# A change to a kernel

A Trainium2 kernel in raw Bass. Each change is traced through the code before it is run; then its result is given, and at the end why.

## The inputs

From the reference program:

~~~python
D_MODEL = 2048
BATCH = 1
SEQ = 512
DEPTH = 1
DEC_BATCH = 8
DEC_SEQ = 1
PAST_LEN = 2048
PAGE_SIZE = 128
N_HEADS = 16
N_KV_HEADS = 2
HEAD_DIM = 64
GROUP = N_HEADS // N_KV_HEADS
ATTN_WIDTH = N_HEADS * HEAD_DIM
KV_WIDTH = N_KV_HEADS * HEAD_DIM
WINDOW = 128
BLOCK = WINDOW
ROPE_THETA = 10000.0
CONV_WIDTH = D_MODEL // 2
CONV_K = 3
D_FF = 5632
PLE_DIM = 256
RMS_EPS = 1e-6
IN_COLS = ATTN_WIDTH + 2 * KV_WIDTH + 3 * CONV_WIDTH + 2 * D_MODEL
kernel_name = "hybrid_swa_sink_shortconv_convffn_step"
_drawn_inputs = setup_inputs
def setup_inputs(seed: int = 0) -> dict:
    key = jax.random.key(seed)
    ks = jax.random.split(key, 26)
    f32 = jnp.float32
    def nrm(k, shape, scale=1.0):
        return jax.random.normal(k, shape, f32) * scale
    def gain(k):
        return 1.0 + 0.05 * jax.random.normal(k, (DEPTH, D_MODEL), f32)
    return {
        "x_prompt": nrm(ks[0], (BATCH, SEQ, D_MODEL)),
        "x_sample": nrm(ks[1], (DEC_BATCH, DEC_SEQ, D_MODEL)),
        "state_attn_k": nrm(ks[2], (DEPTH, DEC_BATCH, WINDOW, N_KV_HEADS, HEAD_DIM)),
        "state_attn_v": nrm(ks[3], (DEPTH, DEC_BATCH, WINDOW, N_KV_HEADS, HEAD_DIM)),
        "state_conv": nrm(ks[4], (DEPTH, DEC_BATCH, CONV_K - 1, CONV_WIDTH)),
        "state_ffn_conv": nrm(ks[5], (DEPTH, DEC_BATCH, CONV_K - 1, D_FF)),
        "p_prompt": nrm(ks[6], (DEPTH, BATCH, SEQ, PLE_DIM)),
        "p_sample": nrm(ks[7], (DEPTH, DEC_BATCH, DEC_SEQ, PLE_DIM)),
        "norm_mix_pre": gain(ks[8]),
        "norm_mix_post": gain(ks[9]),
        "norm_ffn_pre": gain(ks[10]),
        "norm_ffn_post": gain(ks[11]),
        "w_in": nrm(ks[12], (DEPTH, D_MODEL, IN_COLS), D_MODEL ** -0.5),
        "attn_sinks": nrm(ks[13], (DEPTH, N_HEADS), 0.5),
        "conv_w": nrm(ks[14], (DEPTH, CONV_K, CONV_WIDTH), CONV_K ** -0.5),
        "w_attn_branch": nrm(ks[15], (DEPTH, ATTN_WIDTH, D_MODEL), ATTN_WIDTH ** -0.5),
        "w_conv_branch": nrm(ks[16], (DEPTH, CONV_WIDTH, D_MODEL), CONV_WIDTH ** -0.5),
        "b_gate": nrm(ks[17], (DEPTH, 2, D_MODEL), 0.02),
        "w_o": nrm(ks[18], (DEPTH, D_MODEL, D_MODEL), D_MODEL ** -0.5),
        "w_ffn_up": nrm(ks[19], (DEPTH, D_MODEL, 2 * D_FF), D_MODEL ** -0.5),
        "ffn_conv_w": nrm(ks[20], (DEPTH, CONV_K, D_FF), CONV_K ** -0.5),
        "ffn_conv_b": nrm(ks[21], (DEPTH, D_FF), 0.02),
        "w_ffn_down": nrm(ks[22], (DEPTH, D_FF, D_MODEL), D_FF ** -0.5),
        "w_ple": nrm(ks[23], (DEPTH, PLE_DIM, D_MODEL), PLE_DIM ** -0.5),
        "w_ple_gate": nrm(ks[24], (DEPTH, D_MODEL, D_MODEL), D_MODEL ** -0.5),
    }
def setup_inputs(seed=0):
    import zlib
    import numpy as np
    out = dict(_drawn_inputs(seed))
    spreads = {}
    factors = {'attn_sinks': 8.0, 'b_gate': 8.0, 'ffn_conv_b': 5.062}
    for name, (base, spread) in spreads.items():
        noise = np.random.default_rng([zlib.crc32(name.encode()), seed]).standard_normal(out[name].shape)
        drawn = base * np.exp(spread * noise) if base else spread * noise
        out[name] = __import__('jax').numpy.asarray(drawn.astype(out[name].dtype))
    for name, factor in factors.items():
        out[name] = (out[name] * factor).astype(out[name].dtype)
    return out
~~~

## The kernel

This version passes the check below. Parts that the changes do not touch are left out, as marked.

~~~python
from contextlib import ExitStack
import concourse.bass as bass
from concourse import mybir
import numpy as np
P = 128
D = 2048
KD = D // P
TP, TS = 512, 8
T = TP + TS
HALF = T // 2
HD, NH, NKV, GRP = 64, 16, 2, 8
KA = NH * HD // P
# ... lines 13 to 15 left out
KP = PLE // P
# ... lines 17 to 20 left out
KH = 8
U_Q, U_CONV, U_SIG = 2, 6, 18
U_O, N_O = 32, KD // 2
U_UP = U_O + KD // 2
U_DOWN = U_UP + KF
DOWN_NK = (8, 8, 6)
U_GATE = U_DOWN + 8 * 3
U_END = U_GATE + KD // 2
SETS = ((0, U_O, 8), (U_O, 8, 8), (U_UP, KF, 8),
        (U_DOWN, 8, 8), (U_DOWN + 8, 8, 8), (U_DOWN + 16, 8, 6), (U_GATE, 8, 8))
NBR = 2 * KD
PLAIN = (0, U_UP, U_GATE)
BR_H = 14 * U_O
PLE_H = 14 * U_UP + 2 * NBR
NPH = 8
R_BR = U_O + 1
R_PLE = R_BR + NBR // 4 + KD // 2
NR = R_PLE + 1 + U_END - U_UP
# ... lines 39 to 45 left out
STORING = [u for u in range(U_O) if kind(u) in "qgB"]
def stores_before(u):
    return sum(w < u and w % 2 == u % 2 for w in STORING)
def h_of(u, j, h=0):
    return 14 * u + 2 * j + h + (2 * NBR if u >= U_O else 0) + (NPH if u >= U_UP else 0)
def r_of(u):
    return u + 1 + (NBR // 4 if u >= U_O else 0) + (1 if u >= U_UP else 0)
# ... lines 53 to 60 left out
def build(nc, sstream, x_in, p_in, chan_in, sinkp_in, sinks_in, cstate_in, fstate_in,
# ... lines 62 to 65 left out
    with ExitStack() as ctx:
# ... lines 67 to 87 left out
        s_one = sub("s_one", [P, KH * P])
# ... lines 89 to 188 left out
        def scratch(name, shape):
            return nc.dram_tensor(name, shape, f32, kind="Internal").ap()
        q_scr = scratch("q_scr", [P, KA, T])
        a_scr = scratch("a_scr", [P, KA, T])
        b_scr = scratch("b_scr", [P, KA, T])
        g_scr = scratch("g_scr", [KD, P, 2, T])
        x_scr = scratch("x_scr", [P, KD, T])
        x2_scr = scratch("x2_scr", [P, KD, T])
        ple_scr = scratch("ple_scr", [P, KD, T])
        f_scr = scratch("f_scr", [2, P, KF, HALF])
        pair = [ctx.enter_context(nc.psum_tensor(f"pair{i}", [P, 2, 512], f32)) for i in range(4)]
        bank = [pair[2][:, 0, :], pair[2][:, 1, :], pair[3][:, 0, :], pair[3][:, 1, :]]
        def both(i):
            return pair[i][:, :, 0:HALF]
        def two(ap):
            return ap.rearrange("p (h t) -> p h t", h=2)
        def set_of(u):
            return max(s for s, (u0, _, _) in enumerate(SETS) if u >= u0)
        def is_first(u):
            return u == SETS[set_of(u)][0]
        def is_last(u):
            return u == U_END - 1 or is_first(u + 1)
        def nk_of(u):
            return SETS[set_of(u)][2]
        def is_second(u):
            return u > 0 and is_first(u - 1)
        def earlier(u, s=None):
            return sum(p <= (u if s is None else SETS[s][0]) for p in PLAIN)
        def in_fp32(u, j):
# ... lines 218 to 223 stand in the diff
        BR_S = len(SPLIT)
        SPLIT += [("br", m, h) for m in range(NBR) for h in range(2)]
        SPLIT += split_of(range(U_O, U_UP))
        PLE_S = len(SPLIT)
        SPLIT += [("ple", i, 0) for i in range(NPH)]
        SPLIT += split_of(range(U_UP, U_END))
        place = {x: n for n, x in enumerate(SPLIT)}
        def s_of(u, j, h=0):
            return place[u, j, h]
        def used_by(n):
            u, j, h = SPLIT[n]
            if u == "br":
                return BR_H + 2 * j + h
            return PLE_H + j if u == "ple" else h_of(u, j, h)
        def split_src(n):
            u, j, h = SPLIT[n]
            if u == "br":
                r, q = R_BR + j // 4, j % 4
                return r, q, s_raw[r % 2][q][:, h * 4 * P:(h + 1) * 4 * P]
            if u == "ple":
                r, q = R_PLE, j // 2
                return r, q, s_raw[r % 2][q][:, (j % 2) * 4 * P:(j % 2 + 1) * 4 * P]
            return r_of(u), {0: 0, 3: 1, 6: 3}.get(j), w_src(u, j, h)
        def w_src(u, j, h):
            raw = s_raw[r_of(u) % 2]
            src = (raw[0], s_one, raw[0], raw[1], raw[2], raw[1], raw[3])[j]
            n = nk_of(u) // 2 * P
            return src[:, h * n:(h + 1) * n]
        def x_tile(k):
# ... lines 253 to 269 left out
        def slot_free(eng, s, j):
            if s == 1:
                eng.wait_ge(v_used, BR_H + 2 * NBR)
            elif s:
                before = HOLDS[s - 1].index(HOLDS[s][j])
                eng.wait_ge(v_used, h_of(SETS[s][0] - 1, before, 1) + 1)
        def sem(name):
            return ctx.enter_context(nc.semaphore(name))
# ... lines 278 to 312 left out
        ss_prob = sem("ss_prob")
        ss_turned = sem("ss_turned")
        ss_copied = sem("ss_copied")
        ss_out = sem("ss_out")
        as_rdy = sem("as_rdy")
        as_stored = sem("as_stored")
        z_rdy = sem("z_rdy")
        cv_tap = sem("cv_tap")
        cv_rdy = sem("cv_rdy")
        b_rdy = sem("b_rdy")
        gate_rdy = sem("gate_rdy")
        mask_ready = [sem(f"mask_ready{i}") for i in range(2)]
        q_in = [sem(f"q_in{i}") for i in range(2)]
        sc_ready = sem("sc_ready")
        m_ready = sem("m_ready")
        e_ready = sem("e_ready")
        prob_ready = sem("prob_ready")
        pT_ready = sem("pT_ready")
        pT_out = sem("pT_out")
        pv_ready = sem("pv_ready")
        a_rdy = sem("a_rdy")
        a_stored = [sem(f"a_stored{i}") for i in range(2)]
        br_in = [sem(f"br_in{i}") for i in range(4)]
        br_hi_rdy = sem("br_hi_rdy")
        br_rdy = sem("br_rdy")
        g_rd = [sem(f"g_rd{i}") for i in range(2)]
        br_free = sem("br_free")
        merged_ready = sem("merged_ready")
        sq_h_rdy = sem("sq_h_rdy")
# ... lines 342 to 347 stand in the diff
        v_hi_rdy = sem("v_hi_rdy")
        v_lo_rdy = sem("v_lo_rdy")
        v_used = sem("v_used")
        t1_done = sem("t1_done")
        t2_done = sem("t2_done")
        t3_done = sem("t3_done")
        t4_done = sem("t4_done")
        o_hi_rdy = sem("o_hi_rdy")
        o_rdy = sem("o_rdy")
        r1_out = sem("r1_out")
        r2_out = sem("r2_out")
        r5_out = sem("r5_out")
        c11_out = sem("c11_out")
        c12_out = sem("c12_out")
        c21_out = sem("c21_out")
        c22_out = sem("c22_out")
        x_ld = [sem(f"x_ld{i}") for i in range(4)]
        xu_rdy = sem("xu_rdy")
        xn_rdy = sem("xn_rdy")
        x_stored = [sem(f"x_stored{i}") for i in range(4)]
        h2_rdy = sem("h2_rdy")
        p_split_hi = sem("p_split_hi")
        p_split = sem("p_split")
        ple_done = sem("ple_done")
        ple_free = sem("ple_free")
        ple_stored = [sem(f"ple_stored{i}") for i in range(4)]
        conv_tap = sem("conv_tap")
        conv_step = sem("conv_step")
        fconv_ready = sem("fconv_ready")
# ... lines 377 to 392 left out
        def _(sp):
            def load(r, parts=(2, 0, 1, 3)):
                nk = DOWN_NK[2] if r_of(U_DOWN + 16) <= r < r_of(U_GATE) else KH
                for q in parts:
                    if r - 2 == 0:
                        sp.wait_ge(kv_used, (8, 16, 8, 16)[q])
                    elif R_BR <= r - 2 < R_BR + NBR // 4:
                        sp.wait_ge(v_lo_rdy, s_of("br", 4 * (r - 2 - R_BR) + q, 1) + 1)
                    elif r - 2 == R_PLE:
                        sp.wait_ge(v_lo_rdy, PLE_S + 2 * q + 2)
                    elif r >= 2:
                        w, j = unit_of(r - 2), (5, 5, 4, 6)[q]
                        if w in PLAIN:
                            sp.wait_ge(v_used, h_of(w, 0) + (6, 14, 6, 14)[q])
                        elif in_fp32(w, j):
                            sp.wait_ge(v_used, h_of(w, j, 1) + 1)
                        else:
                            sp.wait_ge(v_lo_rdy, s_of(w, j, 1) + 1)
                    sp.dma_start(s_raw[r % 2][q][:, 0:nk * P], sstream[r, q, :, 0:nk * P])\
                      .then_inc(s_rdy[r % 2][q], 16)
            def kv_piece(q, a, b, done):
                c = slice(a % KH * P, (a % KH + b - a) * P)
                sp.dma_start(s_raw[0][q][:, c], sstream[0, q, :, c]).then_inc(done, 16)
            for i, (a, b) in enumerate(X_PARTS):
                sp.dma_start(x_raw[:, a:b, :], x_in[:, a:b, :]).then_inc(x_part[i], 16)
                for q in (a // KH, 2 + a // KH):
                    if i == 0:
                        kv_piece(q, 0, 2, kv_first)
                    elif i > 1:
# ... lines 422 to 432 left out
            def h_store(u):
# ... lines 434 to 438 left out
                elif kind(u) == "B":
# ... lines 440 to 454 left out
            for u in range(U_O - 1):
                h_store(u - 1)
                load(r_of(u) + 2)
            u = U_O - 1
# ... lines 459 to 461 left out
            sp.wait_ge(v_used, h_of(u, 1, 1) + 1)
# ... lines 463 to 466 left out
            load(r_of(u) + 2)
            h_store(u)
            sp.wait_ge(v_used, h_of(u, 6, 1) + 1)
            for i in range(2):
                sp.wait_ge(a_stored[i], 16 * 8)
                sp.wait_ge(h_stored[i], 16 * stores_before(U_O + i))
# ... lines 473 to 480 left out
            def product_done(u, j):
                sp.wait_ge(v_used, h_of(u, j, 1) + 1)
# ... lines 483 to 497 left out
            def f_store(t):
                sp.wait_ge(c21_out, U_UP + t + 1)
# ... lines 500 to 504 left out
            for u in range(U_O, U_O + 7):
                load(r_of(u) + 2)
            u = U_UP - 1
# ... lines 508 to 510 left out
            load(r_of(u) + 2, (2,))
            x_piece(u, x_in, 2, "21")
            load(r_of(u) + 2, (0, 1))
            x_piece(u, x_in, 3, "A")
            load(r_of(u) + 2, (3,))
# ... lines 516 to 527 left out
            load(r_of(U_UP) + 1)
# ... lines 529 to 532 left out
            for t in range(KF):
                u = U_UP + t
                if t:
                    f_store(t - 1)
                if t < KF - 1:
                    load(r_of(u) + 2)
# ... lines 539 to 543 left out
            load(r_of(u) + 2)
# ... lines 545 to 548 left out
            for c in range(3):
                for i in range(8):
                    u = U_DOWN + 8 * c + i
                    if i < 7:
                        load(r_of(u) + 2)
# ... lines 554 to 561 left out
                load(r_of(u) + 2)
            def gate_in(i):
                if i == 0:
                    sp.wait_ge(v_used, h_of(U_GATE - 1, 6, 1) + 1)
                if i == 1:
                    sp.wait_ge(v_used, h_of(U_GATE + 1, 5, 1) + 1)
# ... lines 568 to 592 left out
            load(r_of(U_GATE) + 2)
# ... lines 594 to 596 left out
            for i in range(1, 8):
                u = U_GATE + i
                if u + 2 < U_END:
                    load(r_of(u) + 2)
# ... lines 601 to 609 left out
        def _(pe):
# ... lines 611 to 740 left out
            def banks_free(s, u, j, parity):
                copies = 1 - earlier(u, s)
# ... lines 743 to 756 left out
                if isinstance(u, int) and u - 1 in PLAIN and j in (0, 3):
                    pe.wait_ge(c11_out if j == 0 else c22_out, u)
            def plain_unit(s):
                u, _, nk = SETS[s]
                r = r_of(u)
                if u:
                    for e in (c11_out, c12_out, c22_out, c21_out):
                        pe.wait_ge(e, u)
                for k in range(nk * 2):
                    pe.wait_ge((h_rdy, None, h2_rdy, None, None, None, xn_rdy)[s],
                               (KD if s == S_GATE else 0) + k + 1)
                    for n, outs in enumerate((((0, 1), (1, 1)), ((0, 0), (1, 0)))):
                        q = 2 * n + k // KH
                        if k % KH == 0:
                            pe.wait_ge(s_rdy[r % 2][q], 16 * (r // 2 + 1))
                        for h in range(2):
                            src = (y_sb[:, k, h * HALF:(h + 1) * HALF] if s == S_GATE
                                   else x_half(k, h))
                            a, b = outs[h]
                            mm = pe.matmul(pair[a][:, b, 0:HALF],
                                           s_raw[r % 2][q][:, k % KH * P:(k % KH + 1) * P], src,
                                           start=k == 0, stop=k == nk * 2 - 1, skip_group_check=True)
                    if k >= 2:
                        mm.then_inc(v_used, 1)
            def raw_product(s, u, j, parity):
                nk = SETS[s][2]
                kh, r = nk // 2, r_of(u)
                need = 16 * (r // 2 + 1)
                if True:
                    banks_free(s, u, j, parity)
                    out = bank_of(j, parity)
                    src = raw_of(s, j)
# ... lines 789 to 796 stand in the diff
                                       2 * s + h + 1)
                        elif 3 <= s <= 5:
                            pe.wait_ge(f_in[{0: 0, 3: 2, 5: 3}[j]], 16 * (s - 2))
                        w = w_src(u, j, h)
                        for kk in range(kh):
                            k = h * kh + kk
                            if s == 1 and is_first(u) and j in (0, 3, 5):
                                pe.wait_ge(merged_ready, (k if j == 0 else KH + k) + 1)
                            mm = pe.matmul(out, w[:, kk * P:kk * P + P], src[:, k, :],
                                           start=j in (0, 1, 3) and k == 0, stop=k == nk - 1,
                                           skip_group_check=True)
                        mm.then_inc(v_used, 1)
            def first_unit(s):
                if SETS[s][0] in PLAIN:
                    plain_unit(s)
                    return
                for j in range(7):
                    raw_product(s, SETS[s][0], j, 0)
            def second_unit(s):
                for j in range(7):
                    raw_product(s, SETS[s][0] + 1, j, 1)
            def unit(s, u, parity, also={}):
                u0, _, nk = SETS[s]
                kh = nk // 2
                late = s_of(u0 + 2, 0) - 14 * (u0 + 2)
                if -1 in also:
                    also[-1]()
                for j in range(7):
                    banks_free(s, u, j, parity)
                    out = bank_of(j, parity)
                    hi, lo = o_hi[j], lo_of(s, j)
                    for h in range(2):
                        pe.wait_ge(o_rdy, 14 * s + 2 * low_order(s).index(j) + h + 1)
                        pe.wait_ge(v_lo_rdy, 14 * u + (2 * j + h + late + 1))
# ... lines 831 to 838 left out
                        mm.then_inc(v_used, 1)
# ... lines 840 to 854 left out
            def ple_tile(t):
# ... lines 856 to 858 left out
                if t == 1:
                    pe.wait_ge(c11_out, U_UP)
                    pe.wait_ge(c12_out, U_UP)
                if t == 2:
                    pe.wait_ge(c21_out, U_UP)
# ... lines 864 to 866 left out
                if t % 2 == 0:
                    pe.wait_ge(v_lo_rdy, PLE_S + i + 1)
# ... lines 869 to 875 left out
                mm.then_inc(v_used if t % 2 else ple_done, 1)
            first_unit(0)
            second_unit(0)
            for u in range(2, U_O):
                unit(0, u, u % 2, between(u))
            def branch_step(m, p, n):
                if isinstance(m, int) and m == 0:
                    pe.wait_ge(m_ready, 16)
                elif isinstance(m, int) and m == 1:
# ... lines 885 to 889 left out
                for h in range(2):
                    pe.wait_ge(v_lo_rdy, 2 * m + (BR_S + h + 1))
# ... lines 892 to 903 left out
                    mm.then_inc(v_used, 1)
# ... lines 905 to 939 left out
        def _(act):
            def warm(func, n):
                nc.scalar.activation(table_out[:, n:n + 1], chan[:, 0:1], func)
            def root(n):
                act.wait_ge(inv_ready, n + 1)
                src = nv_a if n == 0 else nv_s
                nc.scalar.activation(rstd[:, :], src[:, :], ACT.Sqrt).then_inc(rstd_ready, 1)
            act.dma_start(chan[:, :], chan_in).then_inc(chan_ready, 16)
            act.wait_ge(pool_set, 1)
            nc.scalar.activation(table_out[:, 6:7], ones[:, 0:1], ACT.Square)
            act.wait_ge(chan_ready, 16)
            for i, (a, b) in enumerate(X_PARTS):
                act.wait_ge(x_part[i], 16 if i < 2 or b % KH == 0 else 48)
                for k in range(a, b):
                    nc.scalar.activation(x_tile(k), two(x_raw[:, k, :]), ACT.Copy,
                                         scale=chan[:, C_MIXPRE + k:C_MIXPRE + k + 1]).then_inc(x_rdy, 1)
                    if k >= 2:
                        act.wait_ge(sq_added, max(k - 2, 1))
                    nc.scalar.activation(sq_a[k % 2][:, :], x_raw[:, k, :], ACT.Square)\
                      .then_inc(sq_ready, 1)
            warm(ACT.Sqrt, 0)
            root(0)
            bias = chan[:, C_BGATE:C_BGATE + 2 * KD]
            nc.scalar.activation(bias, bias, ACT.Copy, scale=0.5).then_inc(bias_half, 1)
            warm(ACT.Exp, 1)
            def v_high(n):
                if n >= len(SPLIT):
                    return
                if n >= 4:
# ... lines 969 to 976 stand in the diff
                nc.scalar.activation(v_hi[:, n % 4, 0:width], src, ACT.Copy,
                                     scale=0.5 if u == "br" else 1.0).then_inc(v_hi_rdy, 1)
            def o_high(s, j):
                u0 = SETS[s][0]
                if s == 1 and j <= 4:
                    act.wait_ge(v_used, BR_H + (NBR if j < 4 else 2 * NBR))
                elif s == 2 and j == 0:
                    act.wait_ge(v_used, PLE_H + NPH)
                elif s:
                    act.wait_ge(v_used, h_of(u0 - 1, j, 1) + 1)
                if s == 2 and 1 <= j <= 4:
                    act.wait_ge(ple_stored[j - 1], 16)
                if s == 2 and j == 5:
                    act.wait_ge(sum_ready, 3)
                if s == S_GATE and j == 6:
                    act.wait_ge(y_stored[0], 32)
                for h in range(2):
                    if j in (1, 2, 4, 6):
                        act.wait_ge({1: t1_done, 2: t2_done, 4: t3_done, 6: t4_done}[j], 2 * s + h + 1)
                    elif 3 <= s <= 5:
                        act.wait_ge(f_in[{0: 0, 3: 2, 5: 3}[j]], 16 * (s - 2))
                    else:
                        act.wait_ge((h_rdy, merged_ready, h2_rdy, None, None, None, xn_rdy)[s],
                                    (KD if s == S_GATE else 0) + (4 * h + 4 if j == 0 else KH + 4 * h + 4))
                    nc.scalar.activation(o_hi[j][:, halves(s, h), :], raw_of(s, j)[:, halves(s, h), :],
                                         ACT.Copy).then_inc(o_hi_rdy, 1)
            def copied(u, j, dst, done):
                act.wait_ge(v_used, h_of(u, j, 1) + 1)
                a, b = ((0, u % 2), (1, 1), (0, u % 2))[j]
# ... lines 1006 to 1020 left out
            def plain_unit(s, d11, d12, d22, d21):
# ... lines 1022 to 1024 left out
                act.wait_ge(v_used, h_of(u, 6, 1) + 1)
                for dst, (a, b), done in ((d11, (0, 1), c11_out), (d12, (1, 1), c12_out),
                                          (d22, (1, 0), c22_out), (d21, (0, 0), c21_out)):
                    if dst is not None:
                        nc.scalar.activation(dst, pair[a][:, b, 0:HALF], ACT.Copy).then_inc(done, 1)
            def second_unit(s, evac):
                u = SETS[s][0] + 1
                nxt = s_of(u + 1, 0)
                for i in range(14):
                    evac(u, i)
                    if u - 1 in PLAIN and i == 1:
                        o_high(s, 5)
                    if u - 1 in PLAIN and u < U_GATE and i == 3:
# ... lines 1038 to 1040 left out
            def unit(u, evac, ahead=14):
                n = s_of(u, 0)
                for i in range(14):
                    if (u, i // 2, i % 2) in place and s_of(u, i // 2, i % 2) + 4 < n + ahead:
                        v_high(s_of(u, i // 2, i % 2) + 4)
# ... lines 1046 to 1048 left out
            def by(s, evac, first=None, last=14):
                u0, n, _ = SETS[s]
                if u0 not in PLAIN:
                    first_unit(s, first or evac)
                second_unit(s, evac)
                for u in range(u0 + 2, u0 + n):
                    unit(u, evac, 16 if u == U_O - 1 else 18 if u == U_UP - 1 else 14 if u == u0 + n - 1 else 18)
            def sq_count(u, m):
                return 4 * (u - U_O) + m if u < U_UP else 1 + 4 * N_O + 4 * (u - U_DOWN - 16) + m
            def y_square(u, m):
# ... lines 1059 to 1061 left out
                i = (u - U_O) if u < U_UP else (u - U_DOWN - 16)
                act.wait_ge((c11_out, c22_out, c12_out, c21_out)[m], u + 1)
                t, half = ((0, 0), (1, 1), (0, 1), (1, 0))[m]
                nc.scalar.activation(sq_h[:, (n if u < U_UP else n + 1) % 2, :],
                                     y_sb[:, 2 * i + t, half * HALF:(half + 1) * HALF],
                                     ACT.Square).then_inc(sq_h_rdy, 1)
            def y_evac(squares, copies):
                def evac(u, i):
                    n = (u - U_O) if u < U_UP else (u - U_DOWN) % 8
# ... lines 1071 to 1073 left out
                    if copies and i == (0 if is_first(u) else 1):
# ... lines 1075 to 1079 left out
                    if squares:
# ... lines 1081 to 1084 left out
                        if i == 0 and not is_first(u):
                            y_square(u - 1, 2)
                        if i == 2 and not is_first(u):
# ... lines 1088 to 1093 left out
            def wo_evac(u, i):
                y_evac(True, True)(u, i)
                if u == U_UP - 1 and i == 7:
# ... lines 1097 to 1148 left out
            def h_evac(u, i):
# ... lines 1150 to 1153 left out
                if i == (0 if is_first(u) else 1):
# ... lines 1155 to 1186 left out
            def br_high(n, k):
                act.wait_ge(br_in[k // 2], 16 * n + 16)
                if n:
                    act.wait_ge(v_used, h_of(U_O - 1, 6, 1) + 1)
                nc.scalar.activation(br_hi[n][:, k, :], br_raw[n][:, k, :], ACT.Copy)\
                  .then_inc(br_hi_rdy, 1)
            for k in range(KA):
                if k == 0:
                    act.wait_ge(v_used, h_of(U_O - 1, 3, 1) + 1)
# ... lines 1196 to 1198 left out
            sigmoid_g(U_O - 1, 0)
            sigmoid_g(U_O - 1, 1)
# ... lines 1201 to 1208 left out
            y_square(U_UP - 1, 2)
            y_square(U_UP - 1, 3)
            def ple_evac(t):
                if t % 2 == 0:
                    act.wait_ge(ple_done, t // 2 + 1)
                else:
                    act.wait_ge(v_used, PLE_H + t // 2 + 1)
                if t < 4:
                    act.wait_ge(v_used, h_of(U_UP - 1, 6, 1) + 1)
                nc.scalar.activation(two(ple_sb[:, t, :]), both((3, 1, 0)[t % 3]), ACT.Copy)\
                  .then_inc(ple_free, 1)
            def square_x(n):
# ... lines 1221 to 1223 left out
                if n == 0:
                    act.wait_ge(v_used, h_of(U_UP - 1, 5, 1) + 1)
# ... lines 1226 to 1253 left out
            def tap(t):
                u = U_UP + t
# ... lines 1256 to 1259 left out
            def up_evac(u, i):
                t = u - U_UP
# ... lines 1262 to 1265 left out
                if i == (0 if is_first(u) else 1):
# ... lines 1267 to 1303 left out
            def gate_evac(u, i):
# ... lines 1305 to 1311 left out
                if i == (0 if is_first(u) else 1):
# ... lines 1313 to 1325 left out
            act.wait_ge(v_used, h_of(U_GATE - 1, 6, 1) + 1)
# ... lines 1327 to 1329 left out
            sigmoid(U_END - 1, 0)
            sigmoid(U_END - 1, 1)
        @block.vector
        def _(dve):
# ... lines 1334 to 1341 left out
            def invert(n):
# ... lines 1343 to 1346 left out
                st.done(dve.tensor_scalar(two(dst[:, :]), both(2 if n else 1), 1.0 / D, EPS,
                                          ALU.mult, ALU.add))
                st.wait()
                dve.reciprocal(dst[:, :], dst[:, :]).then_inc(inv_ready, 1)
            for k in range(1, KD):
                dve.wait_ge(sq_ready, k + 1)
                if k == 1:
                    ins = dve.tensor_tensor(sqacc1[:, :], sq_a[0][:, :], sq_a[1][:, :], ALU.add)
                else:
                    dve.wait_ge(sq_added, k - 1)
                    ins = dve.tensor_tensor(sqacc1[:, :], sqacc1[:, :], sq_a[k % 2][:, :], ALU.add)
# ... lines 1358 to 1362 left out
            def states():
                dve.wait_ge(tab_ready, 16 * 8)
                for nb, wcol, state, dst in ((KA, C_CONVW, cst_sb, cs_s), (KF, C_FCONVW, fst_sb, fs_s)):
# ... lines 1366 to 1373 left out
                    dve.tensor_tensor(dst[:, 0:nb, :], dst[:, 0:nb, :], cst_tmp[:, 0:nb, :],
                                      ALU.add).then_inc(state_done, 1)
# ... lines 1376 to 1391 left out
            def turn_q(r):
# ... lines 1393 to 1396 left out
                dve.tensor_tensor(dst, src, rope_s[:, :], ALU.add).then_inc(rope_done, 1)
# ... lines 1398 to 1411 left out
            def sample_max():
# ... lines 1413 to 1424 left out
                dve.tensor_scalar(sm[:, 1, :], sm[:, 0, :], -1.0, sinks[0:SR, :], ALU.mult, ALU.add)\
# ... lines 1426 to 1428 left out
            def sample_prob():
                dve.wait_ge(ss_exp, 2)
                st.done(dve.tensor_reduce(sm[:, 3, :], ss_sb[:, :, :], AX.X, ALU.add))
                st.wait()
                st.done(dve.tensor_tensor(sm[:, 3, :], sm[:, 3, :], sm[:, 2, :], ALU.add))
# ... lines 1434 to 1448 left out
            def masked(n, g):
# ... lines 1450 to 1454 left out
                for v in range(2):
                    h = 2 * g + v
                    ins = dve.tensor_tensor_reduce(
                        s_sb[:, h, :], bank[g][:, v * 256:(v + 1) * 256], mask_blk[:, :],
                        SCALE, -3.0e38, ALU.add, ALU.max, small[:, 0, h:h + 1])
# ... lines 1460 to 1470 left out
            def probabilities(n):
                dve.wait_ge(e_ready, n + 1)
                st.done(dve.tensor_tensor(small[:, 3, 0:4], small[:, 3, 0:4], small[:, 4, 0:4],
                                          ALU.add))
# ... lines 1475 to 1490 left out
            def conv_tap1(m, n):
# ... lines 1492 to 1495 left out
                st.done(dve.scalar_tensor_tensor(out=c[:, 1:TP], in0=z[:, 0:TP - 1], scalar=conv_w(1, j),
                                                 in1=c[:, 1:TP], op0=ALU.mult, op1=ALU.add))
                st.done(dve.scalar_tensor_tensor(out=c[:, TP:T], in0=z[:, TP:T], scalar=conv_w(2, j),
                                                 in1=cs_s[:, j, :], op0=ALU.mult, op1=ALU.add))
                dve.tensor_copy(ctail[:, j, :], z[:, TP - 2:T])
            def conv_tap0(m, n):
# ... lines 1502 to 1504 left out
                dve.scalar_tensor_tensor(out=c[:, 2:TP], in0=z[:, 0:TP - 2], scalar=conv_w(0, j),
                                         in1=c[:, 2:TP], op0=ALU.mult, op1=ALU.add).then_inc(cv_rdy, 1)
# ... lines 1507 to 1513 left out
            def br_low(n, k):
                dve.wait_ge(br_hi_rdy, KA * n + k + 1)
                dve.tensor_tensor(br_lo[n][:, k, :], br_raw[n][:, k, :],
                                  br_hi[n][:, k, :].bitcast(f32), ALU.subtract).then_inc(br_rdy, 1)
            def v_low(n):
                if n >= len(SPLIT):
                    return
                dve.wait_ge(v_hi_rdy, n + 1)
                src = split_src(n)[2]
                width = src.shape[1]
                high = v_hi[:, n % 4, 0:width].bitcast(f32)
                if SPLIT[n][0] == "br":
                    ins = dve.scalar_tensor_tensor(out=v_lo[:, n % 4, 0:width], in0=src, scalar=0.5,
                                                   in1=high, op0=ALU.mult, op1=ALU.subtract)
                else:
                    ins = dve.tensor_tensor(v_lo[:, n % 4, 0:width], src, high, ALU.subtract)
                ins.then_inc(v_lo_rdy, 1)
            def quarter(u, q, h):
                n = nk_of(u) // 2 * P
                return s_raw[r_of(u) % 2][q][:, h * n:(h + 1) * n]
            def loaded(u, *qs):
                for q in qs:
                    dve.wait_ge(s_rdy[r_of(u) % 2][q], 16 * (r_of(u) // 2 + 1))
            def s1(u, h):
                if u >= U_END:
                    return
                loaded(u, 2, 3)
                if u:
                    last = h if nk_of(u) == nk_of(u - 1) else 1
                    if is_second(u - 1) or is_first(u - 1) and u - 1 not in PLAIN:
# ... lines 1544 to 1549 stand in the diff
                if u >= U_END:
                    return
                loaded(u, 0)
                dve.tensor_tensor(quarter(u, 2, h), quarter(u, 0, h), quarter(u, 2, h), ALU.subtract)\
                   .then_inc(s3_done, 1)
            def s2(u, h):
                if u >= U_END:
# ... lines 1557 to 1563 stand in the diff
                loaded(u, 1)
                if in_fp32(u, 3):
                    dve.wait_ge(v_used, h_of(u, 3, h) + 1)
                dve.wait_ge(s2_done, 2 * (u - earlier(u)) + h + 1)
                dve.tensor_tensor(quarter(u, 1, h), quarter(u, 1, h), quarter(u, 0, h), ALU.subtract)\
                   .then_inc(s4_done, 1)
            def pieces(s, *ns):
                if 3 <= s <= 5:
                    for n in ns:
                        dve.wait_ge(f_in[n], 16 * (s - 2))
            def rows_done(u, k):
                dve.wait_ge(v_used, h_of(u, 0) + max(k - 1, 1))
            def t1(s, h):
                pieces(s, 0, 1)
                if s in (0, 2):
                    rows_done(SETS[s][0], 4 * h + 3)
                k = halves(s, h)
                dve.tensor_tensor(slot_raw["12"][:, k, :], b12_of(s)[:, k, :], raw_of(s, 0)[:, k, :],
                                  ALU.subtract).then_inc(t1_done, 1)
            def t2(s, h):
                pieces(s, 3)
                if h == 0:
                    slot_free(dve, s, 2)
                dve.wait_ge(t1_done, 2 * s + h + 1)
                k = halves(s, h)
                dve.tensor_tensor(raw_of(s, 2)[:, k, :], raw_of(s, 5)[:, k, :], raw_of(s, 1)[:, k, :],
                                  ALU.subtract).then_inc(t2_done, 1)
            def t3(s, h):
                if h == 0:
# ... lines 1593 to 1604 left out
            def o_low(s, j):
                if s == S_GATE and j == 5:
                    slot_free(dve, s, 5)
                for h in range(2):
                    if s < S_GATE or j not in (0, 3, 5):
                        dve.wait_ge(v_used, h_of(SETS[s][0] + 1, j, h) + 1)
# ... lines 1611 to 1617 left out
            def produced(u, j):
                dve.wait_ge(v_used, h_of(u, j, 1) + 1)
# ... lines 1620 to 1651 left out
            def second_unit(s, evac):
                u = SETS[s][0] + 1
                nxt = s_of(u + 1, 0)
# ... lines 1655 to 1673 left out
            def unit(u, evac, last):
                n = s_of(u, 0)
                ahead = 16 if u == U_O - 1 else 14 if last and u != U_UP - 1 else 18
                adds = set_of(u) in (4, 5)
                first = (1, 3, 5, 9) if adds else (9,)
                for i in range(14):
                    if i in first:
                        evac(u, i)
                    if (u, i // 2, i % 2) in place and s_of(u, i // 2, i % 2) + 4 < n + ahead:
                        v_low(s_of(u, i // 2, i % 2) + 4)
                    if is_second(u - 1) and i == (5 if u > U_GATE else 1):
# ... lines 1685 to 1687 left out
                    if i in (8, 9) and u != U_O - 1 and u + 1 not in PLAIN:
                        s1(u + 1, i - 8)
                    if i in (10, 11) and u != U_O - 1 and u + 1 not in PLAIN:
# ... lines 1691 to 1695 left out
            def by(s, evac, first=None):
                u0, n, _ = SETS[s]
                if u0 in PLAIN:
# ... lines 1699 to 1704 left out
            def sums(u, i, d11, d12, d22):
                if i == 7:
                    produced(u, 3)
                    dve.wait_ge(r1_out, u + 1 - earlier(u))
                    dve.tensor_tensor(d11, y_bank, d11, ALU.add).then_inc(c11_out, 1)
                if i == 9:
                    produced(u, 4)
                    dve.wait_ge(r5_out, u + 1 - earlier(u))
                    dve.tensor_tensor(d22, x_bank(u), d22, ALU.add).then_inc(c22_out, 1)
                if i == 11:
                    produced(u, 5)
                    dve.wait_ge(r2_out, u + 1 - earlier(u))
                    dve.tensor_tensor(d12, z_bank, d12, ALU.add).then_inc(c12_out, 1)
            def sq_count(u, m):
                return 4 * (u - U_O) + m if u < U_UP else 4 * N_O + 4 * (u - U_DOWN - 16) + m
            def add_square(u, m):
# ... lines 1721 to 1724 left out
                dve.tensor_tensor(sq_acc[:, half, :], sq_acc[:, half, :], sq_h[:, n % 2, :], ALU.add)\
                   .then_inc(sq_h_added, 1)
            def y_evac(adds, squares=False):
                def evac(u, i):
                    n = (u - U_O) if u < U_UP else (u - U_DOWN) % 8
                    ta, tb = y_sb[:, 2 * n, :], y_sb[:, 2 * n + 1, :]
                    d11, d12, d21, d22 = ta[:, 0:HALF], ta[:, HALF:T], tb[:, 0:HALF], tb[:, HALF:T]
                    if adds and i == 1:
                        produced(u, 0)
                        dve.tensor_tensor(d11, x_bank(u), d11, ALU.add).then_inc(r1_out, 1)
                    if adds and i == (2 if is_first(u) else 3):
                        produced(u, 1)
                        dve.tensor_tensor(d22, z_bank, d22, ALU.add).then_inc(r5_out, 1)
                    if adds and i == 5:
                        produced(u, 2)
                        dve.tensor_tensor(d12, x_bank(u), d12, ALU.add).then_inc(r2_out, 1)
                    sums(u, i, d11, d12, d22)
                    if squares:
                        if i == 2 and not is_first(u):
                            add_square(u - 1, 2)
                        if i == 4 and not is_first(u):
# ... lines 1746 to 1750 left out
                    if i == 13:
                        produced(u, 6)
                        if adds:
                            dve.tensor_tensor(d21, x_bank(u), d21, ALU.add).then_inc(c21_out, 1)
# ... lines 1755 to 1762 left out
            def h_evac(u, i):
# ... lines 1764 to 1827 left out
                if u == U_O - 1 and i == 12:
# ... lines 1829 to 1838 left out
            def branch(m):
                dve.wait_ge(v_used, BR_H + 2 * m + 2)
# ... lines 1841 to 1843 left out
                if m < KD:
                    if m == 0:
                        dve.wait_ge(v_used, h_of(U_O - 1, 6, 1) + 1)
                    dve.scalar_tensor_tensor(out=row, in0=g, scalar=1.0, in1=both(2 + m % 2),
                                             op0=ALU.add, op1=ALU.mult).then_inc(br_free, 1)
                else:
                    if m > KD:
                        dve.wait_ge(merged_ready, t)
                    dve.scalar_tensor_tensor(out=two(ma_sb[:, :]), in0=g, scalar=1.0, in1=both(2 + m % 2),
                                             op0=ALU.add, op1=ALU.mult).then_inc(br_free, 1)
                    dve.wait_ge(br_free, m + 1)
                    dve.tensor_tensor(row, row, two(ma_sb[:, :]), ALU.add).then_inc(merged_ready, 1)
            v_low(BR_S + 2)
            v_low(BR_S + 3)
            for m in range(NBR):
# ... lines 1859 to 1867 left out
                if m == NBR - 2:
                    both_halves(s1, U_O)
                    both_halves(s3, U_O)
            dve.wait_ge(merged_ready, KD)
            def wo_evac(u, i):
                y_evac(False, True)(u, i)
                if u == U_UP - 1 and i == 9:
                    p_low()
            by(1, wo_evac)
            add_square(U_UP - 1, 2)
            add_square(U_UP - 1, 3)
            def new_x(gain, turn, after={}):
# ... lines 1880 to 1883 left out
                def add(k):
                    dve.wait_ge(xu_rdy, KD * turn + k + 1)
                    dve.tensor_tensor(two(y_sb[:, k, :]), two(y_sb[:, k, :]), x_tile(k), ALU.add)\
# ... lines 1887 to 1890 left out
                for k in range(1, KD):
                    product(k)
                    add(k - 1)
                    if k in after:
                        after[k]()
                add(KD - 1)
# ... lines 1897 to 1912 left out
            def conv(t, step):
# ... lines 1914 to 1917 left out
                if step == 0:
                    dve.wait_ge(c11_out, U_UP + t + 1)
                    dve.wait_ge(c12_out, U_UP + t + 1)
                    if t:
                        dve.wait_ge(gelu_ready, t)
                    dve.scalar_tensor_tensor(out=fcv[:, TP:T], in0=z[:, TP + 2:T + 2], scalar=w(2),
                                             in1=fs_s[:, t, :], op0=ALU.mult, op1=ALU.add)\
                       .then_inc(conv_step, 1)
                    dve.tensor_copy(ftail[:, t, :], z[:, TP:T + 2])
                if step == 1:
                    dve.wait_ge(conv_tap, t + 1)
                    dve.scalar_tensor_tensor(out=fcv[:, 0:TP], in0=z[:, 1:TP + 1], scalar=w(1),
                                             in1=fcv[:, 0:TP], op0=ALU.mult, op1=ALU.add)\
                       .then_inc(conv_step, 1)
                if step == 2:
                    dve.wait_ge(conv_step, 2 * t + 2)
                    dve.scalar_tensor_tensor(out=fcv[:, 0:TP], in0=z[:, 2:TP + 2], scalar=w(2),
                                             in1=fcv[:, 0:TP], op0=ALU.mult, op1=ALU.add)\
                       .then_inc(fconv_ready, 1)
            def f_out(t):
                u = U_UP + t
# ... lines 1939 to 1947 left out
            def up_evac(u, i):
                t = u - U_UP
# ... lines 1950 to 1981 left out
            def gate_add(u, n):
# ... lines 1983 to 1988 left out
                dve.tensor_tensor(d[:, n, :], d[:, n, :], xx, ALU.add).then_inc(x_out, 1)
# ... lines 1990 to 2002 left out
            for n in range(2):
                gate_mul(U_END - 1, n)
                gate_add(U_END - 1, n)
        @block.gpsimd
        def _(pool):
# ... lines 2008 to 2016 left out
            pool.dma_start(k_cache[:, :, 1:BLK], kcache_in).then_inc(kc_in, 16)
            pool.wait_ge(v_stored, 2)
            pool.wait_ge(state_done, 2)
            pool.wait_ge(tail_out, 32)
            pool.dma_start(v_cache[1:BLK, :, :], vcache_in).then_inc(kc_in, 16)
            pool.dma_start(v_cache[0:1, :, :], v_new[:, :]).then_inc(kc_in, 16)
            pool.memset(ss_sb[:, :, :], 0.0).then_inc(pool_set, 1)
            pool.wait_ge(as_rdy, 1)
            pool.dma_start(a_scr[:, :, TP:T], as_st[:, :, :]).then_inc(as_stored, 16)
            def mask_load(i):
                pool.dma_start(mask_blk[:, :], mask_in[i, :, :]).then_inc(mask_ready[i], 16)
            def q_load(n):
                blk, w = n // 4, n % 4
                pool.dma_start(q_blk[n % 2][:, :, :],
                               q_scr[:, 2 * w:2 * w + 2, blk * BLK:(blk + 1) * BLK])\
                    .then_inc(q_in[n % 2], 16)
            for i in range(2):
                pool.wait_ge(h_stored[i], 16 * stores_before(U_CONV + i))
            mask_load(0)
            q_load(0)
            q_load(1)
            for n in range(16):
                if n + 2 < 16:
                    pool.wait_ge(sc_ready, 2 * n + 2)
                    q_load(n + 2)
                if n == 3:
                    pool.wait_ge(m_ready, 4)
                    mask_load(1)
                pool.wait_ge(a_rdy, n + 1)
# ... lines 2046 to 2057 stand in the diff
    v = {n: np.asarray(a) for n, a in inputs.items()}
    f = np.float32
    pairs = np.concatenate([np.r_[HD * t:HD * t + HD, HD * (t + GRP):HD * (t + GRP) + HD]
                            for t in range(GRP)])
    w_in, up, down = v["w_in"][0], v["w_ffn_up"][0], v["w_ffn_down"][0]
    qw, kvw = w_in[:, 0:NH * HD], w_in[:, NH * HD:NH * HD + 2 * P]
    c0 = NH * HD + 2 * P
    cw = KA * P
    def quads(w1, w2, k1, k2):
        nk, nt = len(k1), w1.shape[1] // P
        out = np.zeros((nt, 4, P, KH * P), f)
        for n, (w, k) in enumerate(((w1, k1), (w1, k2), (w2, k1), (w2, k2))):
            rows = np.concatenate([w[P * b:P * b + P] for b in k])
            out[:, n, :, :nk * P] = (rows.reshape(nk, P, nt, P).transpose(2, 1, 0, 3)
                                     .reshape(nt, P, nk * P))
        return out
    def tiles(w, odd):
        return w.reshape(w.shape[0], -1, 2, P)[:, :, odd].reshape(w.shape[0], -1)
    def branch(w):
        return w.reshape(KA, P, KD, P).transpose(2, 1, 0, 3).reshape(KD // 4, 4, P, KH * P)
    lower, upper = range(KH), range(KH, 2 * KH)
    def pairs_of(w):
        return quads(tiles(w, 0), tiles(w, 1), lower, upper)
    wp = v["w_ple"][0]
    ple = wp.reshape(KP, P, 4, 4, P).transpose(2, 1, 3, 0, 4).reshape(1, 4, P, KH * P)
    g0 = c0 + 3 * cw
    gates = quads(w_in[:, g0:g0 + D], w_in[:, g0 + D:g0 + 2 * D], lower, upper)
    conv = np.stack([pairs_of(w_in[:, c0 + o:c0 + o + cw]) for o in (cw, 2 * cw, 0)], 1)
    sparts = [quads(kvw[:, 0:P], kvw[:, P:2 * P], lower, upper), gates[0:U_Q], pairs_of(qw[:, pairs]),
              conv.reshape(-1, 4, P, KH * P), gates[U_Q:],
              branch(v["w_conv_branch"][0]), branch(v["w_attn_branch"][0][pairs]),
              pairs_of(v["w_o"][0]), ple, quads(up[:, :FF], up[:, FF:], lower, upper)]
# ... lines 2090 to 2093 left out
    sstream = np.concatenate(sparts)
# ... lines 2095 to 2128 left out
    feeds = dict(
        sstream=sstream, x=x, p=p, chan=chan, sinkp=sinkp, sinks=sinks,
# ... lines 2131 to 2164 left out
~~~

## The check

Each version is built for the chip and then run in the instruction-level simulator with its race detector on. The run must end, and the outputs must be finite and agree with the reference within bounds. A version can fail by a data race, a semaphore race, a deadlock, NaN or inf, wrong values, a read of memory that it has not written, or a refusal by the build. The simulator fills memory that was never written with NaN and refuses most reads of bytes that still belong to an earlier tile.

## Change 1, to the kernel above

~~~diff
--- before.py
+++ after.py
@@ -218,6 +218,13 @@
             return is_first(u) or is_second(u)
         def low_order(s):
             return (0, 3, 1, 5, 2, 4, 6) if s == len(SETS) - 1 else (0, 1, 2, 3, 4, 5, 6)
+        def summed(u):
+            return sum(w not in PLAIN for w in range(U_O + 1, u + 1))
+        def sum_ready_1(eng, u, h):
+            if u > U_O:
+                eng.wait_ge(s1_dma, 16 * summed(u))
+            else:
+                eng.wait_ge(s1_done, 2 * (u - earlier(u)) + h + 1)
         def split_of(units):
             return [(u, j, h) for u in units for j in range(7) if not in_fp32(u, j) for h in range(2)]
         SPLIT = split_of(range(U_O))
@@ -342,6 +349,8 @@
         sq_h_added = sem("sq_h_added")
         s_rdy = [[sem(f"s_rdy{i}{q}") for q in range(4)] for i in range(2)]
         s1_done = sem("s1_done")
+        s1_load = sem("s1_load")
+        s1_dma = sem("s1_dma")
         s2_done = sem("s2_done")
         s3_done = sem("s3_done")
         s4_done = sem("s4_done")
@@ -789,8 +798,10 @@
                     for h in range(2):
                         if j in (0, 3, 6):
                             pe.wait_ge(s_rdy[r % 2][{0: 0, 3: 1, 6: 3}[j]], need)
+                        elif j == 1:
+                            sum_ready_1(pe, u, h)
                         else:
-                            pe.wait_ge({1: s1_done, 2: s2_done, 4: s3_done, 5: s4_done}[j],
+                            pe.wait_ge({2: s2_done, 4: s3_done, 5: s4_done}[j],
                                        2 * (u - earlier(u)) + h + 1)
                         if j in (1, 2, 4, 6):
                             pe.wait_ge({1: t1_done, 2: t2_done, 4: t3_done, 6: t4_done}[j],
@@ -969,8 +980,10 @@
                     act.wait_ge(v_used, used_by(n - 4) + 1)
                 u, j, h = SPLIT[n]
                 r, q, src = split_src(n)
-                if q is None:
-                    act.wait_ge({1: s1_done, 2: s2_done, 4: s3_done, 5: s4_done}[j], 2 * (u - earlier(u)) + h + 1)
+                if j == 1 and u != "br" and u != "ple":
+                    sum_ready_1(act, u, h)
+                elif q is None:
+                    act.wait_ge({2: s2_done, 4: s3_done, 5: s4_done}[j], 2 * (u - earlier(u)) + h + 1)
                 else:
                     act.wait_ge(s_rdy[r % 2][q], 16 * (r // 2 + 1))
                 width = src.shape[1]
@@ -1544,6 +1557,8 @@
                         dve.wait_ge(v_used, h_of(u - 1, 1, last) + 1)
                     if u - 1 not in PLAIN:
                         dve.wait_ge(s2_done, 2 * (u - 1 - earlier(u - 1)) + last + 1)
+                if u > U_O:
+                    return
                 dve.tensor_tensor(w_src(u, 1, h), quarter(u, 2, h), quarter(u, 3, h), ALU.add)\
                    .then_inc(s1_done, 1)
             def s3(u, h):
@@ -1557,7 +1572,7 @@
                     return
                 if in_fp32(u, 0):
                     dve.wait_ge(v_used, h_of(u, 0, h) + 1)
-                dve.wait_ge(s1_done, 2 * (u - earlier(u)) + h + 1)
+                sum_ready_1(dve, u, h)
                 dve.tensor_tensor(quarter(u, 0, h), w_src(u, 1, h), quarter(u, 0, h), ALU.subtract)\
                    .then_inc(s2_done, 1)
             def s4(u, h):
@@ -2046,12 +2061,31 @@
                 blk, w = n // 4, n % 4
                 pool.dma_start(a_scr[:, 2 * w:2 * w + 2, blk * BLK:(blk + 1) * BLK],
                                a_st[n % 2][:, :, :]).then_inc(a_stored[n % 2], 16)
+            def add_first_sum(u):
+                if u in PLAIN:
+                    return
+                n = nk_of(u) * P
+                w = u - 2 if u - 1 in PLAIN else u - 1
+                if in_fp32(w, 1):
+                    pool.wait_ge(v_used, h_of(w, 1, 1) + 1)
+                else:
+                    pool.wait_ge(v_lo_rdy, s_of(w, 1, 1) + 1)
+                pool.wait_ge(s2_done, 2 * (w - earlier(w)) + 2)
+                if u > U_O + 1:
+                    pool.wait_ge(s1_dma, 16 * summed(u - 1))
+                pool.dma_start(s_one[:, 0:n], sstream[r_of(u), 2, :, 0:n]).then_inc(s1_load, 16)
+                pool.wait_ge(s1_load, 16 * summed(u))
+                pool.dma_start(s_one[:, 0:n], sstream[r_of(u), 3, :, 0:n], accum_op=ALU.add).then_inc(s1_dma, 16)
+            for u in range(U_O + 1, U_UP):
+                add_first_sum(u)
             pool.wait_ge(h2_rdy, KD)
             for c in (2, 3):
                 pool.wait_ge(x_stored[c], 16)
             for z in fzb:
                 pool.memset(z[:, 0:2], 0.0).then_inc(pool_set, 1)
             pool.memset(sq_acc[:, :, :], 0.0).then_inc(sq_h_added, 1)
+            for u in range(U_UP, U_END):
+                add_first_sum(u)
 def kernel(**inputs):
     import concourse.bacc as bacc
     from concourse.bass_utils import run_bass_kernel_spmd
~~~

### Trace

**Step 1. The hunks in order.**
- `summed`, `sum_ready_1`: for `u > U_O` readers of S1 wait on `s1_dma`; otherwise on `s1_done` as before.
- Two new semaphores, `s1_load` and `s1_dma`.
- PE `raw_product`: the j=1 wait goes through `sum_ready_1(pe, u, h)`.
- ACT `v_high`: the same for integer units with j=1.
- DVE `s1`: returns before its add when `u > U_O`, after its waits.
- DVE `s2`: the wait for S1 goes through `sum_ready_1`.
- Pool: `add_first_sum(u)` loads sstream quarter 2 into `s_one`, then accumulates quarter 3 by DMA. It runs for units 33 to 39, then, after the `sq_acc` memset, for 40 to 115.

**Step 2. Constants and counts.** U_O = 32, KD // 2 = 8, so U_UP = 40. KF is D_FF / 128 = 44, so U_DOWN = 84, U_GATE = 108 and U_END = 116. PLAIN is 0, 40, 108. `summed(33)` = 1, `summed(39)` = 7, `summed(40)` = 7, `summed(41)` = 8, `summed(84)` = 51, `summed(107)` = 74, `summed(109)` = 75, `summed(115)` = 81. `add_first_sum` returns for 40 and 108, so it issues exactly one pair per counted unit. The targets on `s1_dma` are 16, 32, ..., 1296, and each is reached by the DMA of its own unit.

**Step 3. Are the bytes the same sum?** The old add was `quarter(u, 2, h) + quarter(u, 3, h)` into `w_src(u, 1, h)`, a slice of `s_one` of nk/2·128 columns. The SP load fills those quarters from `sstream[r, q, :, 0:nk * P]`. The new DMAs take `sstream[r_of(u), 2, :, 0:n]` and index 3 with n = nk·128. For nk = 8, n is 1024; for units 100 to 107, nk = 6 and n = 768, halves of 384. The values match, both halves are covered, and `s_one` is `KH * P` = 1024 wide. The DRAM copy is an input, so the in-place `s3`, which overwrites the SBUF quarter 2, cannot disturb it.

**Step 4. Is the accumulating DMA legal and ordered?** The Trainium skill's DMA page ties accumulation during a DMA to the GpSimd queue, and both are issued there. It also warns that nothing orders two DMAs on one queue, and that an accumulate loses an intervening write. Here `pool.wait_ge(s1_load, 16 * summed(u))` stands between them. The first trip waits 16, the last 1296. No second `s1_load` can be in flight: the next load waits `s1_dma` at `16 * summed(u - 1)`, which follows the earlier load's full count. Thus partial increments from a later DMA cannot satisfy an earlier wait, on either semaphore. For u = 41 the previous sum is `summed(40)` = 7, the sum of unit 39, as needed. The destination names each element once. The dtype declaration of `s_one` is inside `sub`, left out; no cast is visible, and GpSimd would be the queue permitted one.

**Step 5. Does the first DMA overwrite S1 while a reader remains?** Readers of `s_one` for unit w are `s2`, and either PE product 1 or the splits `v_high` and `v_low`.
- u = 33: w = 32, a first unit, so fp32. Pool waits `v_used` at `h_of(32, 1, 1) + 1` = 14·32 + 3 + 64 + 1 = 516, and `s2_done` at 2·31 + 2 = 64. Both PE halves and both s2 halves are behind it.
- u = 36: w = 35, split. `v_lo_rdy` at `s_of(35, 1, 1) + 1` means that v_low of half 1 is complete; it waited `v_hi_rdy` at n + 1, so ACT's read is complete too. Half 0 precedes it on both engines.
- u = 41: w = 39, because 40 is plain and never uses `s_one`. The `s2_done` target is 2·38 + 2 = 78; unit 41 makes 79 and 80.
- u = 85: w = 84, fp32; `v_used` at 14·84 + 3 + 72 + 1 = 1252, counting 64 branch and 8 ple increments, the same numbering the passing waits use.
- u = 109: w = 107, split; `s2_done` covers it.
The write of unit 32's S1 by DVE is ordered as well, since `s2` of 32 waits for `s1_done`. Every reader closes.

**Step 6. Do readers of the new sum wait?** PE j=1 in `raw_product`: yes. ACT `v_high`: yes, and `v_low` follows `v_hi_rdy`. DVE `s2`: yes. The condition `u != "br" and u != "ple"` leaves those entries to the `s_rdy` branch, where their q is not None. PE in `unit` reads only split copies. No printed reader of `s_one` remains on a stale `s1_done`.

**Step 7. What did the removed add protect?** `s3` writes quarter 2 after `loaded(u, 0)` only; it relied on `s1` having waited `loaded(u, 2, 3)`. The return stands below those waits, so DVE still waits. The removed read of quarters 2 and 3 only shrinks the SP load's obligations, which remain keyed to j = 4 and j = 6. The `s2_done` and `v_used` waits in `s1` survive as well. The same-engine write then read of `s_one` on DVE has become a DMA write behind `s1_dma`.

**Step 8. Can the engines wait in a circle?** The Pool's dependence is on whole unit w, where DVE used half h. In a middle trip, while DVE runs `unit(35, ...)`, the previous unit's ahead of 18 covers entries through n + 17, so v_low for (35, 0) and (35, 1) is already done, and s2 of 35 ran in the previous unit. Pool can therefore finish S1 of 36 before DVE reaches `s2(36)` and ACT reaches (36, 1). At i = 12 and 13 ACT waits on that same DMA, which needs nothing later from ACT.

For second units w is fp32: Pool needs PE product 1 of w. The printed DVE `s1` already waited `v_used` at `h_of(u - 1, 1, last) + 1` there, and both halves of `s1` come before s2 in the ordinary unit at i = 8 and 9. The order in the first and second units is left out, but the extra demand is only half 1 against half 0.

**Step 9. Is the Pool itself blocked at a bad time?** Its first loop follows all sixteen attention blocks, which precede U_O. Unit 39's sum needs only unit 38's readers, so the loop ends before `h2_rdy` can reach KD. Nothing before that point needs the later `fzb` memsets, which already waited on `h2_rdy`. The `sq_acc` memset still precedes the second loop. For 41, Pool waits for `h2_rdy` first; h2 comes from the new-x phase after unit 39, and the printed lines show no need of S1 of 41 there. A DVE two-port operation can delay SWDGE descriptors by the port lock, as the SBUF page says, but only for one instruction.

**Step 10. Early writing and space.** Pool may now write `s_one` for 109 while unit 107 still runs. This is harmful only if `sub` overlays `s_one` with another buffer in the gate transition; `sub` is left out. No buffer is added, only two semaphores, whose total is not printed.

**Step 11. Weighing.** No printed line leaves an access unordered, a count off, or a cycle. The riskiest new access is the plain load over unit w's S1; it is closed by the `v_used` or `v_lo_rdy` wait together with `pool.wait_ge(s2_done, 2 * (w - earlier(w)) + 2)`. The remaining doubts are the unseen DVE order in second units and the overlay of `s_one`. The forecast is a pass.

Verdict before the run: it passes the check (chance of passing: 80 in 100).

### Result

The version passed the check. It also gave the right result on a Trainium2 chip.

## Why change 1 passed

A near version failed with a data race:

~~~text
RaceCondition: Single-core race (core 0)
WRITE(s_one_57) without proper synchronization with prior op READ(s_one_57) which is Activation instruction #852, but this WRITE is only synchronized with Activation instructions through #850. The current op is SDMA packets on SWDGE queue 0 (qPoolDynamic) engines 0,1,2,3,4,5,6,7,8,9,10,11,12,13,14,15 (#44 on engine 0).
Prior Instruction I-15254 : ACT Activation wait:S[s1_dma]>=32 out=[dt.float32r@v_hi_58_set+1536:[[2048, 128], [1, 512]]] in=[dt.float32@s_one_57_set+512:[[1024, 128], [1, 512]], 0, 1, 0] func=ActivationFunctionType.Copy  update:S[v_hi_rdy]++1
[cut]
~~~

From that version to this one:

~~~diff
--- before.py
+++ after.py
@@ -2066,8 +2066,12 @@
                     return
                 n = nk_of(u) * P
-                if is_second(u - 1) or is_first(u - 1) and u - 1 not in PLAIN:
-                    pool.wait_ge(v_used, h_of(u - 1, 1, 1) + 1)
-                if u - 1 not in PLAIN:
-                    pool.wait_ge(s2_done, 2 * (u - 1 - earlier(u - 1)) + 2)
+                w = u - 2 if u - 1 in PLAIN else u - 1
+                if in_fp32(w, 1):
+                    pool.wait_ge(v_used, h_of(w, 1, 1) + 1)
+                else:
+                    pool.wait_ge(v_lo_rdy, s_of(w, 1, 1) + 1)
+                pool.wait_ge(s2_done, 2 * (w - earlier(w)) + 2)
+                if u > U_O + 1:
+                    pool.wait_ge(s1_dma, 16 * summed(u - 1))
                 pool.dma_start(s_one[:, 0:n], sstream[r_of(u), 2, :, 0:n]).then_inc(s1_load, 16)
                 pool.wait_ge(s1_load, 16 * summed(u))
~~~

The weak point is the reuse of `s_one`. The Pool's plain load for unit u must come after every reader of the earlier sum: DVE's `s2`; for a split unit also ACT's `v_high` and DVE's `v_low`; for an fp32 unit also PE's product 1. `s2_done` shows that the reads of `s2` ended, but, for unit 34, not that ACT's copy of half 1 did. ACT's are covered by `pool.wait_ge(v_lo_rdy, s_of(w, 1, 1) + 1)`: `v_low` runs only after `dve.wait_ge(v_hi_rdy, n + 1)`, so that count proves the copy complete.

The near version lacked this wait. Its message shows an ACT copy that had waited `s1_dma` for 32, which is `16 * summed(34)`, and read `s_one` from column 512: half 1 of unit 34. The racing write is likely the load for unit 35. There `is_second(34)` and `is_first(34)` are both false, so only `s2_done` at 68 was awaited, which does not order this ACT copy.

In the kernel before the change DVE wrote the sum itself, in `s1(u + 1, i - 8)`, in its own queue after the `v_low` calls that had waited for ACT. Moving the write to the Pool lost that order. For unit 41 the near version had neither wait, since 40 is plain; that was not run to a message. The new `w` skips plain units. The rule comes from the message and the code: a wait must cover each reader.

The trace in hindsight. The forecast was right. Step 5 decided it, with its u = 36 case: `v_lo_rdy` carries ACT's read. At u = 109 the `s2_done` target is 2·105 + 2 = 212; the reads of `v_high` and `v_low` are also covered by `v_lo_rdy` at `s_of(107, 1, 1) + 1`, a wait that the near version lacked. Step 8 is false in "For second units w is fp32": for 41 and 109, w is 39 and 107, both split, and the `v_used` wait in `s1` is skipped there because 40 and 108 are plain. Step 8's "s2 of 35 ran in the previous unit" rested on left-out lines. The pass settles, for these runs, the unseen DVE order and the overlay doubt of step 10.

To carry over. When a buffer's write moves from an engine whose queue order covered other engines' reads to a DMA on another queue, list every reader of the old contents, and check that each has a wait that proves its completion, across skipped units too.
